# A change to a kernel

A Trainium2 kernel in Tile. Each change is traced through the code before it is run; then its result is given, and at the end why.

## The inputs

From the reference program:

~~~python
D_MODEL = 1024
BATCH = 1
SEQ = 1024
DEPTH = 1
PLE_DIM = 256
MLA_HEADS = 8
QK_NOPE = 64
QK_ROPE = 32
V_HEAD = 64
Q_LORA = 384
KV_LORA = 256
ROPE_THETA = 10000.0
Q_BLOCK = 128
SSM_WIDTH = 512
SSM_GROUP = 16
SSM_GROUPS = SSM_WIDTH // SSM_GROUP
SSM_STATE = 64
DT_MIN = 1e-3
DT_MAX = 1e-1
D_FF = 2816
LN_EPS = 1e-5
RMS_EPS = 1e-6
ALPHA = (2.0 * DEPTH) ** 0.25
BETA = (8.0 * DEPTH) ** -0.25
MLA_WIDTH = MLA_HEADS * V_HEAD
SPLIT_POINTS = (Q_LORA,
                Q_LORA + KV_LORA,
                Q_LORA + KV_LORA + QK_ROPE,
                Q_LORA + KV_LORA + QK_ROPE + SSM_WIDTH,
                Q_LORA + KV_LORA + QK_ROPE + SSM_WIDTH + D_MODEL)
IN_COLS = Q_LORA + KV_LORA + QK_ROPE + SSM_WIDTH + 2 * D_MODEL
kernel_name = "hybrid_mla_s5_macaron_deepnorm_encoder"
_first_inputs = setup_inputs
_narrow_inputs = setup_inputs
~~~

The reference program's inputs, by name, type and shape:

~~~text
x: float32 [1, 1024, 1024]
p: float32 [1, 1, 1024, 256]
ffn1_w1: float32 [1, 1024, 2816]
ffn1_w3: float32 [1, 1024, 2816]
ffn1_w2: float32 [1, 2816, 1024]
ln1_g: float32 [1, 1024]
ln1_b: float32 [1, 1024]
w_in: float32 [1, 1024, 3232]
q_norm_g: float32 [1, 384]
kv_norm_g: float32 [1, 256]
w_uq: float32 [1, 384, 8, 96]
w_uk: float32 [1, 256, 8, 64]
w_uv: float32 [1, 256, 8, 64]
w_o_attn: float32 [1, 512, 1024]
ssm_lam_re_f: float32 [1, 32, 64]
ssm_lam_im_f: float32 [1, 32, 64]
ssm_log_dt_f: float32 [1, 32]
ssm_b_re_f: float32 [1, 32, 64, 16]
ssm_b_im_f: float32 [1, 32, 64, 16]
ssm_c_re_f: float32 [1, 32, 16, 64]
ssm_c_im_f: float32 [1, 32, 16, 64]
ssm_lam_re_b: float32 [1, 32, 64]
ssm_lam_im_b: float32 [1, 32, 64]
ssm_log_dt_b: float32 [1, 32]
ssm_b_re_b: float32 [1, 32, 64, 16]
ssm_b_im_b: float32 [1, 32, 64, 16]
ssm_c_re_b: float32 [1, 32, 16, 64]
ssm_c_im_b: float32 [1, 32, 16, 64]
ssm_d: float32 [1, 32, 16]
w_glu: float32 [1, 512, 512]
w_o_ssm: float32 [1, 512, 1024]
w_out: float32 [1, 1024, 1024]
ln2_g: float32 [1, 1024]
ln2_b: float32 [1, 1024]
ffn2_w1: float32 [1, 1024, 2816]
ffn2_w3: float32 [1, 1024, 2816]
ffn2_w2: float32 [1, 2816, 1024]
ln3_g: float32 [1, 1024]
ln3_b: float32 [1, 1024]
ple_w_proj: float32 [1, 256, 1024]
ple_w_gate: float32 [1, 1024, 1024]
ln4_g: float32 [1, 1024]
ln4_b: float32 [1, 1024]
~~~

## The kernel

This version passes the check below. Parts that the changes do not touch are left out, as marked.

~~~python
from contextlib import ExitStack
from itertools import chain
import concourse.bass as bass
from concourse import mybir
from concourse.masks import make_identity
from concourse._compat import with_exitstack
F32 = mybir.dt.float32
F32R = mybir.dt.float32r
BF16 = mybir.dt.bfloat16
I32 = mybir.dt.int32
AF = mybir.ActivationFunctionType
ALU = mybir.AluOpType
AX = mybir.AxisListType
PSUM = bass.MemoryType.PSUM
DRAM = bass.MemoryType.DRAM
ALPHA = 2.0 ** 0.25
LN_EPS = 1e-5
RMS_EPS = 1e-6
D = 1024
NF = 22
# ... lines 21 to 28 stand in the diff
    enter = ctx.enter_context
    V, S, G, PE = nc.vector, nc.scalar, nc.gpsimd, nc.tensor
    cst = enter(tc.tile_pool(name="cst", bufs=1))
    wts = enter(tc.tile_pool(name="wts", bufs=3))
    xts = enter(tc.tile_pool(name="xts", bufs=4))
    sml = enter(tc.tile_pool(name="sml", bufs=4))
    dram = enter(tc.tile_pool(name="dram", bufs=1, space=DRAM))
    pup = enter(tc.tile_pool(name="pup", bufs=2, space=PSUM))
    pdn = enter(tc.tile_pool(name="pdn", bufs=4, space=PSUM))
    idt = cst.tile([128, 128], F32, name="idt")
    make_identity(nc, idt)
    def split(src, hi, lo):
        S.activation(hi, src, AF.Copy)
        V.tensor_tensor(out=lo, in0=src, in1=hi.bitcast(F32), op=ALU.subtract)
    def load_raw(src, n=1024):
        raw = wts.tile([128, n], F32, tag="raw", bufs=RAW, name="raw")
        nc.sync.dma_start(raw, src)
        return raw
    def wload(src, tag="u", pool=None, bufs=None, n=1024):
        pool = pool or wts
        raw = load_raw(src, n)
        hi = pool.tile([128, n], F32R, tag=tag + "h", bufs=bufs, name="whi")
        lo = pool.tile([128, n], F32R, tag=tag + "l", bufs=bufs, name="wlo")
        split(raw, hi, lo)
        return hi, lo
    def mm3(out, pairs):
        n, last = 0, 3 * len(pairs) - 1
        for (ah, al), (bh, bl) in pairs:
            for a, b in ((ah, bh), (ah, bl), (al, bh)):
                PE.matmul(out, lhsT=a, rhs=b, start=(n == 0), stop=(n == last))
                n += 1
    def xtiles():
        hi = [xts.tile([128, 8, 512], F32R, tag="x", name="xhi") for _ in range(2)]
        lo = [xts.tile([128, 8, 512], F32R, tag="x", name="xlo") for _ in range(2)]
        return hi, lo
    def up(ps, w, xT, h):
        wh, wl = w
        mm3(ps, [((wh[:, k * 128:k * 128 + 128], wl[:, k * 128:k * 128 + 128]),
                  (xT[0][h][:, k, :], xT[1][h][:, k, :])) for k in range(8)])
    def up_pair(ps, ws, xT, h):
        for k in range(8):
            ks = slice(k * 128, k * 128 + 128)
            for p, (wh, wl) in zip(ps, ws):
# ... lines 72 to 83 stand in the diff
                        op0=ALU.add, op1=ALU.mult)
        scratch = pool.tile([128, 1024], BF16, tag="s", bufs=2, name="scr")
        S.activation(scratch, a, AF.Square, bias=nm, accum_out=sq)
        V.tensor_scalar(out=v, in0=sq, scalar1=1.0 / D, scalar2=LN_EPS, op0=ALU.mult, op1=ALU.add)
        S.activation(sq, v, AF.Sqrt)
        V.reciprocal(y, sq)
        V.tensor_tensor(out=sq, in0=y, in1=y, op=ALU.mult)
        V.tensor_tensor(out=sq, in0=sq, in1=v, op=ALU.mult)
        V.tensor_scalar(out=sq, in0=sq, scalar1=-0.5, scalar2=1.5, op0=ALU.mult, op1=ALU.add)
        V.tensor_tensor(out=rs, in0=y, in1=sq, op=ALU.mult)
        if out is not None:
            cs = [slice(c, c + 512) for c in (0, 512)]
            for c in cs:
                V.scalar_tensor_tensor(out=a[:, c], in0=a[:, c], scalar=nm, in1=gt[:, c], op0=ALU.add, op1=ALU.mult)
            for c in cs:
                V.scalar_tensor_tensor(out=a[:, c], in0=a[:, c], scalar=rs, in1=bt[:, c], op0=ALU.mult, op1=ALU.add)
                nc.sync.dma_start(out[:, c], a[:, c])
            return
        V.tensor_tensor(out=nm, in0=nm, in1=rs, op=ALU.mult)
        S.activation(a, a, AF.Identity, bias=nm, scale=rs)
        G.tensor_tensor(out=a, in0=a, in1=gt, op=ALU.mult)
        V.tensor_tensor(out=a, in0=a, in1=bt, op=ALU.add)
    def transpose_in(a, j, xT, late):
        hi, lo = xT
        h, c = divmod(j, 4)
        cs = slice(c * 128, c * 128 + 128)
        n = 4 if late else 8
        for k0 in range(0, 8, n):
            t = (pdn if late else pup).tile([128, n * 128], F32, tag="dn" if late else "up", name="tln")
# ... lines 113 to 123 stand in the diff
            while ready:
                bring(True)
        for j, sums in steps:
            layer_norm(acc[j], sums, gt, bt, pool)
            ready.append(j)
            if len(ready) > lag:
                bring(False)
# ... lines 131 to 137 stand in the diff
                mm3(p, [((h[0][:, js], h[1][:, js]), (w[0][:, ns], w[1][:, ns]))
                        for h, w in zip(hs, ws)])
                a = acc[j][:, ns]
                if first or last:
                    V.scalar_tensor_tensor(out=a, in0=a, scalar=ALPHA if first else 1.0, in1=p,
                                           op0=ALU.mult, op1=ALU.add,
                                           accum_out=sums[:, n:n + 1] if last else None)
# ... lines 145 to 181 stand in the diff
    gbd = dram.tile([8, 128, 1024], F32, name="gbd")
    mbd = dram.tile([8, 128, 1024], F32, name="mbd")
    latd = dram.tile([6, 128, 1024], F32, name="latd")
    rmsd = dram.tile([2, 128, 1024], F32, name="rmsd")
    ud = dram.tile([4, 128, 1024], F32, name="ud")
    zd = dram.tile([4, 128, 1024], F32, name="zd")
    def half(state, h):
        for w, p in zip(*state):
            up(p[:, h * 512:h * 512 + 512], w, x1T, h)
    def begin(jobs):
        state = ([wload(A[src][m]) for src, m, _, _ in jobs],
                 [pup.tile([128, 1024], F32, tag="up", name="pg") for _ in jobs])
        half(state, 0)
        return state
    def project(ev, jobs, state=None):
        state = state or begin(jobs)
        half(state, 1)
        for (_, m, func, dst), p in zip(jobs, state[1]):
            o = ev.tile([128, 1024], F32, tag="ev", bufs=2, name="og")
            S.activation(o, p, func)
            nc.sync.dma_start(dst[m], o)
        return o
# ... lines 204 to 244 stand in the diff
    def latents(ev, tp):
        ones = tp.tile([128, 128], F32R, name="ones")
        G.memset(ones.bitcast(F32), 1.0)
        def t(tag, dt=F32):
            return tp.tile([128, 512], dt, tag=tag, name="r" + tag)
        for i, (m0, n) in enumerate(((0, 3), (3, 2))):
            tot = [t("t0"), t("t1")]
            for m in range(m0, m0 + n):
                o = project(ev, [("w_lat", m, AF.Copy, latd)])
                for h in range(2):
                    sq = tot[h] if m == m0 else t(f"t{2 + h}")
                    S.activation(sq, o[:, h * 512:h * 512 + 512], AF.Square)
# ... lines 257 to 261 left out
                p = pdn.tile([128, 512], F32, tag="dn", name="pms")
# ... lines 263 to 275 left out
    def attention(ap, ssm_out, second):
        Ps, qs, vts, pts, wq = {}, {}, {}, {}, []
        ap.tile([128, 1024], F32, tag="P", bufs=3, name="P0")
# ... lines 279 to 284 left out
        G.tensor_tensor(out=kr, in0=kr, in1=tab, op=ALU.mult)
# ... lines 286 to 291 left out
        def values(hd):
            w = wload(A["w_uv"][hd // 4], n=512)
            vt = bp.tile([128, 8, 512], F32R, tag="vt", bufs=1, name="vt")
            for j in range(8):
                p = pdn.tile([128, 512], F32, tag="dn", name="pv")
                js = slice(j * 128, j * 128 + 128)
# ... lines 298 to 303 left out
        def keys(pr):
            w = wload(A["w_uk"][pr], n=256)
            for h in range(2):
                sl = slice(h * 512, h * 512 + 512)
                p = pdn.tile([128, 512], F32, tag="dn", name="pk")
# ... lines 309 to 313 left out
        def queries(hd, h):
            e = hd % 2
            R = (even, odd)[e]
            if h == 0:
                wq[:] = wload(A["w_uq"][hd], n=384)
                qs[hd] = [ap.tile([128, 1024], F32R, tag=t, bufs=2, name=t) for t in ("qh", "ql")]
# ... lines 320 to 322 left out
            sl = slice(h * 512, h * 512 + 512)
            qh, ql = (q[:, sl] for q in qs[hd])
            p = pdn.tile([128, 512], F32, tag="dn", name="pq")
# ... lines 326 to 335 left out
        def weights(i):
            hd, n = divmod(i, 8)
# ... lines 338 to 340 left out
            cs = slice(n * 128, n * 128 + 128)
            p = pup.tile([128, 1024], F32, tag="up", name="ps")
            for h in range(2):
                sl = slice(h * 512, h * 512 + 512)
                mm3(p[:, sl], [((qh[r, cs], ql[r, cs]), (kh[r, sl], kl[r, sl]))])
            mx = sml.tile([128, 1], F32, tag="mx", name="mx")
            sm = sml.tile([128, 1], F32, tag="sm", name="sm")
            V.reduce_max(mx, p, axis=AX.X)
            V.tensor_scalar(out=mx, in0=mx, scalar1=-SCALE, scalar2=None, op0=ALU.mult)
            P = ap.tile([128, 1024], F32, tag="P", bufs=3, name="P")
            S.activation(P, p, AF.Exp, bias=mx, scale=SCALE, accum_out=sm)
            V.reciprocal(sm, sm)
            G.tensor_scalar(out=P, in0=P, scalar1=sm, scalar2=1.0, op0=ALU.mult, op1=ALU.mult)
            Ps[i] = P
# ... lines 355 to 363 stand in the diff
                tp = pdn.tile([128, 512], F32, tag="dn", name="tpp")
                for k in range(4):
                    PE.transpose(tp[:, k * 128:k * 128 + 128],
                                 P[:, (q * 4 + k) * 128:(q * 4 + k) * 128 + 128], idt)
                h, l = pts[i // 2][q]
                split(tp.rearrange("p (k n) -> p k n", k=4), h[:, :, cs], l[:, :, cs])
        def mix(i):
            hd, n = divmod(i, 4)
            pr, e = divmod(hd, 2)
            vt, pt = vts[hd // 4], pts.pop(i)
            p = pdn.tile([128, 512], F32, tag="dn", name="pov")
            c0 = (pr % 2) * 256 + e * 128
# ... lines 376 to 383 left out
            cs = slice(n * 256, n * 256 + 256)
            S.activation(Oh[r, pr, cs], o[r], AF.Copy)
            G.tensor_tensor(out=Ol[r, pr, cs], in0=o[r], in1=Oh[r, pr, cs].bitcast(F32), op=ALU.subtract)
        def ahead(i):
            hd, n = divmod(i, 8)
# ... lines 389 to 404 left out
        bp = second()
# ... lines 406 to 422 left out
    aside, left = ExitStack(), ExitStack()
    pool = lambda stack, name, **kw: stack.enter_context(
        tc.tile_pool(name=name, bufs=1, reuse_waits="tile", **kw))
    sp = pool(left, "s5")
    s5p = pool(left, "s5p")
    step = s5_branch(tc, A, ud, zd, sp, s5p, dram, pdn, idt)
# ... lines 429 to 435 left out
        for _ in range(1 if t in (0, 7) else 2):
            project(sp, [gates.pop(0)])
    last = next(step)
# ... lines 439 to 451 left out
    sh, sl_ = [shp.tile([128, 4, 1024], F32R, name=n) for n in ("sh", "sl")]
    with tc.tile_pool(name="s5z", bufs=1, reuse_waits="tile") as zp:
# ... lines 454 to 456 left out
        wg = [wload(A["w_glu"][i]) for i in range(2)]
# ... lines 458 to 469 left out
        for m in range(4):
            w = wg[m // 2]
            p = pup.tile([128, 1024], F32, tag="up", name="pglu")
            for h in range(2):
                cs = slice(h * 512, h * 512 + 512)
# ... lines 475 to 490 left out
    gt = []
    def ssm_out(ms):
        for mm in ms:
            w = wload(A["w_o_ssm"][mm])
            for m in (2 * mm, 2 * mm + 1):
                if m % 4 == 0:
                    gt[:] = [xts.tile([128, 4, 1024], F32, tag="x", name="gb")]
                    for i in range(4):
                        nc.sync.dma_start(gt[0][:, i, :], gbd[m + i])
                o = gt[0][:, m % 4, :]
                p = pup.tile([128, 1024], F32, tag="up", name="pyb")
                for h in range(2):
                    sl = slice(h * 512, h * 512 + 512)
                    mm3(p[:, sl], [(wk, (sh[:, k, sl], sl_[:, k, sl])) for k, wk in enumerate(slab4(w, m % 2))])
                    V.tensor_tensor(out=o[:, sl], in0=o[:, sl], in1=p[:, sl], op=ALU.mult)
                nc.sync.dma_start(mbd[m], o)
    mp = pool(left, "mla")
    def second():
        shs.close()
        return pool(aside, "mlb", side="right")
# ... lines 511 to 521 stand in the diff
            if m % 4 == 0:
                mg[:] = [xts.tile([128, 4, 1024], F32, tag="x", name="mg") for _ in range(2)]
                for t, src in zip(mg, (mbd, gad)):
                    for i in range(4):
                        nc.sync.dma_start(t[:, i, :], src[m + i])
            mb, ga = [t[:, m % 4, :] for t in mg]
            hh = fp.tile([128, 1024], F32R, tag="hh", bufs=HB, name="mh")
            hl = fp.tile([128, 1024], F32R, tag="hl", bufs=HB, name="ml")
            hs.append((hh, hl))
            p = pup.tile([128, 1024], F32, tag="up", name="pya")
            for h in range(2):
                sl = slice(h * 512, h * 512 + 512)
                mm3(p[:, sl], [(wk, (Oh[:, k, sl], Ol[:, k, sl])) for k, wk in enumerate(slab4(w, m % 2))])
# ... lines 535 to 537 left out
                split(t, hh[:, sl], hl[:, sl])
        def mix():
            todo = None
            for c0, c1 in ((0, 2), (2, 5), (5, 8)):
                hs, ws = [], []
                for m in range(c0, c1):
                    if m % 2 == 0:
                        w = wload(A["w_o_attn"][m // 2])
                    merge(m, w, hs, ws)
                if todo:
                    for step in down(acc, *todo, c0 == 2, False):
                        pass
                todo = hs, ws
# ... lines 551 to 597 stand in the diff
    V, S, G, PE = nc.vector, nc.scalar, nc.gpsimd, nc.tensor
    MUL, ADD, SUB = ALU.mult, ALU.add, ALU.subtract
    def tile(shape, tag, bufs=1, dt=F32):
        return pool.tile([128] + shape, dt, tag=tag, bufs=bufs, name=tag)
    def load(name, shape):
        t = tile(shape, name)
        nc.sync.dma_start(t, A[name])
        return t
    slots, room = {}, []
    def t32(name):
        if name not in slots:
            if not room:
                t = tile([16, 32], ("t2", "t3", "Xr")[len(slots) // 16])
# ... lines 611 to 615 left out
    def ts(out, a, s1, op0, s2=None, op1=None, eng=G):
# ... lines 617 to 625 left out
        G.tensor_scalar(out=w, in0=a, scalar1=s, scalar2=None, op0=op0)
        G.tensor_tensor(out=out, in0=w, in1=b, op=op1)
# ... lines 628 to 635 left out
        ts(q, z, 1.4426950408889634, MUL, MAGIC, ADD, eng=V)
        ts(q, q, MAGIC, SUB, eng=V)
# ... lines 638 to 640 left out
        ts(p, p, 1.0, ADD, eng=V)
        ts(q, q, 127.0, ADD, 0.0, ALU.max, eng=V)
        ts(q, q, 8388608.0, MUL, eng=V)
# ... lines 644 to 650 left out
    def sincos(sn, cs, x):
# ... lines 652 to 657 left out
        s0, c0, b0, h0 = t32("s0"), t32("c0"), t32("b0"), t32("h0")
# ... lines 659 to 662 left out
        ts(c0, p2, 1.0, ADD, eng=V)
# ... lines 664 to 692 left out
    dt, mag, sn, cs = t32("dt"), t32("mag"), t32("sn"), t32("cs")
# ... lines 694 to 737 left out
    for i, src in enumerate((Pr, Pi)):
# ... lines 739 to 771 left out
    def gen(t):
# ... lines 773 to 781 left out
        V.tensor_scalar(out=Vi, in0=Vi, scalar1=-1.0, scalar2=None, op0=MUL)
# ... lines 783 to 786 left out
            ps = pdn.tile([128, 512], F32, tag="dn", name="pw")
# ... lines 788 to 793 left out
        for src, o in zip((br, bi), bd):
# ... lines 795 to 797 left out
        pk = pdn.tile([128, 512], F32, tag="dn", name="pkx")
# ... lines 799 to 807 left out
        V.scalar_tensor_tensor(out=K[0:64, c], in0=eye[0:64, :], scalar=dsk[0:64, t:t + 1], in1=K[0:64, c],
                               op0=MUL, op1=ADD)
        nc.sync.dma_start(kd[t], K[0:64, :])
        M = tile([4, 128], "M", 2)
# ... lines 812 to 818 left out
    def scan(t, ops):
# ... lines 820 to 822 left out
            e = pdn.tile([128, 512], F32, tag="dn", name="pe")
# ... lines 824 to 830 left out
        t1, t2, t3, t4 = [tile([4, 128], f"t{i}") for i in range(4)]
# ... lines 832 to 840 left out
        X = x1, x3 = tile([4, 128], "Xr"), tile([4, 128], "Xi")
# ... lines 842 to 853 left out
    def read_out(t, ops, X):
        Vf, _, M, _ = ops
        yp = pdn.tile([128, 512], F32, tag="dn", name="py")
        for g in range(4):
            o = yp[:, g * 128:g * 128 + 128]
            PE.matmul(o, lhsT=M[:, g, :], rhs=U[:, 4 * t + g, :], start=True, stop=False)
            for i in range(2):
                last = PE.matmul(o, lhsT=Vf[i][:, g, :], rhs=X[i][:, g, :], start=False, stop=(i == 1))
# ... lines 862 to 875 left out
    for t in range(8):
        X = scan(t, ops)
        nxt = gen(t + 1) if t < 7 else None
        yield
        last = read_out(t, ops, X)
        ops = nxt
    yield last
def pack(inputs):
# ... lines 884 to 886 left out
    def slab(w):
        k, m = w.shape
        return w.reshape(k // 128, 128, m // 128, 128).transpose(2, 1, 0, 3).reshape(m // 128, 128, k)
    def slab2(w):
        t = slab(w)
        m, _, k = t.shape
        return t.reshape(m // 2, 2, 128, k).transpose(0, 2, 1, 3).reshape(m // 2, 128, 2 * k)
    def rows2(w):
        k, n = w.shape
        return w.reshape(k // 256, 2, 128, n).transpose(0, 2, 1, 3).reshape(k // 256, 128, 2 * n)
    x = a["x"][0]
    out["x"] = x
    out["xT"] = x.reshape(128, 2, 4, 8, 128).transpose(1, 4, 3, 2, 0).reshape(2, 128, 8, 512)
# ... lines 900 to 906 stand in the diff
    kr = w[:, 640:672]
    ks = np.concatenate([kr[:, 16:], kr[:, :16]], 1)
    out["w_lat"] = slab(np.concatenate([w[:, :640], ks, kr, kr, ks], 1))
    out["w_u"] = slab(w[:, 672:1184])
    out["w_ga"], out["w_gb"] = slab(w[:, 1184:2208]), slab(w[:, 2208:3232])
    out["norm_g"] = np.concatenate([a["q_norm_g"][0], a["kv_norm_g"][0]]).reshape(5, 128).T
    uq = a["w_uq"][0]
    cols = []
    for h in range(HEADS):
        n, r = uq[:, h, :64], uq[:, h, 64:]
        s = np.concatenate([r[:, 16:], r[:, :16]], 1)
        cols += [n, r, s] if h % 2 == 0 else [s, r, n]
# ... lines 919 to 964 left out
~~~

## The check

Each version is built for the chip and then run in the instruction-level simulator with its race detector on. The run must end, and the outputs must be finite and agree with the reference within bounds. A version can fail by a data race, a semaphore race, a deadlock, NaN or inf, wrong values, a read of memory that it has not written, or a refusal by the build. The simulator fills memory that was never written with NaN and refuses most reads of bytes that still belong to an earlier tile. Tile gives a tile its slot at its first write; tiles of one tag take their slots in the order in which the code first writes them, while other ready work may be reordered; a deadlock over slots is found when the kernel is built.

## Change 1, to the kernel above

~~~diff
--- before.py
+++ after.py
@@ -21,8 +21,10 @@
 HEADS = 8
 SCALE = 96.0 ** -0.5
 CH = 3
-HB = 4
+HB = 3
 RAW = 4
+NP = NF // 2
+DUOS = [(p, min(2, NP - p)) for p in range(0, NP, 2)]
 @with_exitstack
 def layer_kernel(ctx, tc, A):
     nc = tc.nc
@@ -72,12 +74,10 @@
                 for i, (a, b) in enumerate(((wh, xT[0]), (wh, xT[1]), (wl, xT[0]))):
                     PE.matmul(p, lhsT=a[:, ks], rhs=b[h][:, k, :],
                               start=(k == 0 and i == 0), stop=(k == 7 and i == 2))
-    def ln_params(g, b):
-        gt = cst.tile([128, D], F32, tag="lng", name="lng")
-        bt = cst.tile([128, D], F32, tag="lnb", name="lnb")
-        nc.sync.dma_start(gt, g.to_broadcast([128, D]))
-        nc.sync.dma_start(bt, b.to_broadcast([128, D]))
-        return gt, bt
+    def ln_params(t, g, b):
+        for i, src in enumerate((g, b)):
+            nc.sync.dma_start(t[:, i, :], src.to_broadcast([128, D]))
+        return t[:, 0, :], t[:, 1, :]
     def layer_norm(a, sums, gt, bt, pool, out=None):
         nm, sq, v, y, rs = [sml.tile([128, 1], F32, tag=f"ln{i}", name=f"ln{i}") for i in range(5)]
         V.tensor_scalar(out=nm, in0=sums[:, 0:1], scalar1=sums[:, 1:2], scalar2=-1.0 / D,
@@ -113,11 +113,50 @@
             for k in range(n):
                 PE.transpose(t[:, k * 128:k * 128 + 128], a[:, (k0 + k) * 128:(k0 + k) * 128 + 128], idt)
             split(t.rearrange("p (k n) -> p k n", k=n), hi[h][:, k0:k0 + n, cs], lo[h][:, k0:k0 + n, cs])
-    def norm_in(steps, acc, gt, bt, xT, pool, done=None, lag=3):
+    def blocks_of(xa, tb, tc_, td):
+        a, b = slice(0, 4), slice(4, 8)
+        return {1: [t[:, a, :] for t in xa], 2: [t[:, b, :] for t in xa],
+                6: [t[:, a, :] for t in tb], 5: [t[:, b, :] for t in tb],
+                7: [t[:, a, :] for t in tc_], 3: [t[:, b, :] for t in tc_],
+                4: [td[:, a, :], td[:, b, :]]}
+    def transpose_sums(a, j, X, pool):
+        (xa, tb, tc_, td), c = X, j % 4
+        cs = slice(c * 128, c * 128 + 128)
+        def turned(src):
+            t = pup.tile([128, 1024], F32, tag="up", name="tln")
+            for k in range(8):
+                PE.transpose(t[:, k * 128:k * 128 + 128], src[:, k * 128:k * 128 + 128], idt)
+            return t
+        def k8(t):
+            return t.rearrange("p (k n) -> p k n", n=128)
+        if j < 4:
+            t = turned(a[j])
+            split(k8(t), xa[0][:, :, cs], xa[1][:, :, cs])
+            return
+        l, r = slice(0, 512), slice(512, 1024)
+        t1 = turned(a[j - 4])
+        pool = pool[0]
+        o = pool.tile([128, 1024], F32, tag="v", bufs=4, name="xo")
+        S.activation(o, t1, AF.Copy)
+        t2 = turned(a[j])
+        p = pool.tile([128, 1024], F32, tag="v", bufs=4, name="xp")
+        V.tensor_tensor(out=p[:, r], in0=t2[:, l], in1=o[:, l], op=ALU.subtract)
+        V.tensor_tensor(out=p[:, l], in0=t2[:, r], in1=p[:, r], op=ALU.subtract)
+        split(k8(p), tb[0][:, :, cs], tb[1][:, :, cs])
+        q = pool.tile([128, 1024], F32, tag="v", bufs=4, name="xq")
+        S.activation(q[:, r], t2[:, r], AF.Copy)
+        V.tensor_tensor(out=q[:, l], in0=q[:, r], in1=t2[:, l], op=ALU.subtract)
+        G.tensor_tensor(out=o[:, l], in0=o[:, r], in1=p[:, l], op=ALU.subtract)
+        split(k8(q), tc_[0][:, :, cs], tc_[1][:, :, cs])
+        split(k8(o[:, l]), td[:, 0:4, cs], td[:, 4:8, cs])
+    def norm_in(steps, acc, gt, bt, xT, pool, done=None, lag=3, sums_in=None):
         ready = []
         def bring(late):
             j = ready.pop(0)
-            transpose_in(acc[j], j, xT, late)
+            if sums_in:
+                transpose_sums(acc, j, xT, sums_in)
+            else:
+                transpose_in(acc[j], j, xT, late)
             if done:
                 done(j)
         def finish():
@@ -131,7 +170,7 @@
         return finish
     def down(acc, hs, ws, first, last):
         for j in range(8):
-            sums = sml.tile([128, 2], F32, tag="sums", name="sums")
+            sums = sml.tile([128, 2], F32, tag="sums", bufs=8, name="sums")
             for n in range(2):
                 js, ns = slice(j * 128, j * 128 + 128), slice(n * 512, n * 512 + 512)
                 p = pdn.tile([128, 512], F32, tag="dn", name="pd")
@@ -145,37 +184,159 @@
                 else:
                     V.tensor_tensor(out=a, in0=a, in1=p, op=ALU.add)
             yield j, sums
-    def ffn(fp, acc, xT, w1, w3, w2, lead=None, between=None, after_first=None):
-        cuts = [0, 1] + list(range(1 + CH, NF + 1, CH))
-        for c0, c1 in zip(cuts, cuts[1:]):
-            hs, ws = [], []
-            for m in range(c0, c1):
-                a, b = lead() if m == 0 and lead else (wload(w1[m]), wload(w3[m]))
-                ws.append(wload(w2[m], "d", fp, CH))
-                pa = pup.tile([128, 1024], F32, tag="up", name="pa")
-                pb = pup.tile([128, 1024], F32, tag="up", name="pb")
-                hh = fp.tile([128, 1024], F32R, tag="hh", bufs=HB, name="hh")
-                hl = fp.tile([128, 1024], F32R, tag="hl", bufs=HB, name="hl")
-                hs.append((hh, hl))
-                for h in range(2):
-                    sl = slice(h * 512, h * 512 + 512)
-                    if m == 0 and lead:
-                        up_pair((pa[:, sl], pb[:, sl]), (a, b), xT, h)
-                    else:
-                        up(pa[:, sl], a, xT, h)
-                        up(pb[:, sl], b, xT, h)
-                    if m == 0 and h == 0 and between:
-                        between()
-                    s = fp.tile([128, 512], F32, tag="s", bufs=2, name="s")
-                    S.activation(s, pa[:, sl], AF.Silu)
-                    V.scalar_tensor_tensor(out=s, in0=s, scalar=0.5, in1=pb[:, sl],
-                                           op0=ALU.mult, op1=ALU.mult)
-                    split(s, hh[:, sl], hl[:, sl])
-            if c0 == 0 and after_first:
-                after_first()
-            for step in down(acc, hs, ws, c0 == 0, c1 == NF):
-                if c1 == NF:
-                    yield step
+    def prod(out, a, b, first):
+        n = 0
+        for k in range(4):
+            ks = slice(k * 128, k * 128 + 128)
+            for x, y in ((a[0], b[0]), (a[0], b[1]), (a[1], b[0])):
+                PE.matmul(out, lhsT=x[:, ks], rhs=y[:, k, :], start=(first and n == 0), stop=(n == 11),
+                          skip_group_check=True)
+                n += 1
+    def slabs_in(src, p):
+        return load_raw(src[p]), load_raw(src[p + NP])
+    def sums_of(fp, r1, r2, hl=None):
+        l, r = slice(0, 512), slice(512, 1024)
+        if hl is None:
+            hl = [wts.tile([128, 1024], F32R, tag=t, name=n) for t, n in (("uh", "whi"), ("ul", "wlo"))]
+            split(r1, *hl)
+        c = fp.tile([128, 1024], F32, tag="v", bufs=4, name="c")
+        V.tensor_tensor(out=c[:, r], in0=r2[:, l], in1=r2[:, r], op=ALU.add)
+        V.tensor_tensor(out=c[:, l], in0=c[:, r], in1=r1[:, l], op=ALU.subtract)
+        sh, sl = [wts.tile([128, 1024], F32R, tag=t, name=n) for t, n in (("uh", "shi"), ("ul", "slo"))]
+        split(c, sh, sl)
+        V.tensor_tensor(out=r2[:, l], in0=r1[:, l], in1=r2[:, l], op=ALU.subtract)
+        th, tl = [fp.tile([128, 1024], F32R, tag="v", bufs=4, name=n) for n in ("thi", "tlo")]
+        split(r2, th, tl)
+        V.tensor_tensor(out=r1[:, l], in0=r1[:, r], in1=c[:, l], op=ALU.subtract)
+        f = fp.tile([128, 1024], F32R, tag="v", bufs=4, name="fhl")
+        split(r1[:, l], f[:, l], f[:, r])
+        return {1: (hl[0][:, l], hl[1][:, l]), 2: (hl[0][:, r], hl[1][:, r]),
+                6: (sh[:, l], sl[:, l]), 5: (sh[:, r], sl[:, r]),
+                7: (th[:, l], tl[:, l]), 4: (th[:, r], tl[:, r]), 3: (f[:, l], f[:, r])}
+    def ffn_up(fp, X, w1, w3, hd, lead):
+        l, r = slice(0, 512), slice(512, 1024)
+        def big(name):
+            return fp.tile([128, 1024], F32, tag="a", bufs=8, name=name)
+        def product(A, B, left, right, d21, begun=None):
+            x, z = begun or start(A, B)
+            y = pup.tile([128, 512], F32, tag="up", name="py")
+            S.activation(left[:, l], x, AF.Copy)
+            prod(x, A[6], B[6], False)
+            V.tensor_tensor(out=left[:, l], in0=left[:, l], in1=z, op=ALU.add)
+            S.activation(left[:, r], x, AF.Copy)
+            prod(y, A[5], B[5], True)
+            S.activation(right[:, r], y, AF.Copy)
+            prod(x, A[7], B[7], False)
+            V.tensor_tensor(out=right[:, r], in0=right[:, r], in1=x, op=ALU.add)
+            prod(y, A[3], B[3], False)
+            V.tensor_tensor(out=left[:, r], in0=left[:, r], in1=y, op=ALU.add)
+            prod(x, A[4], B[4], False)
+            d21(x)
+        def banks():
+            return [pdn.tile([128, 512], F32, tag="dn", name=n) for n in ("px", "pz")]
+        def start(A, B):
+            x, z = banks()
+            prod(x, A[1], B[1], True)
+            prod(z, A[2], B[2], True)
+            return x, z
+        for p in range(NP):
+            begun = None, None
+            if p == 0:
+                rest, begun = lead(banks, start)
+                A1 = rest[0]()
+            else:
+                A1 = sums_of(fp, *slabs_in(w1, p))
+            s1, s2 = big("s1"), big("s2")
+            product(A1, X, s1, s2, lambda x: S.activation(s2[:, l], x, AF.Silu), begun[0])
+            S.activation(s1, s1, AF.Silu)
+            S.activation(s2[:, r], s2[:, r], AF.Silu)
+            A3 = rest[1]() if p == 0 else sums_of(fp, *slabs_in(w3, p))
+            e1, e2 = big("e1"), big("e2")
+            def times(x):
+                V.scalar_tensor_tensor(out=s2[:, l], in0=s2[:, l], scalar=0.5, in1=x, op0=ALU.mult, op1=ALU.mult)
+            product(A3, X, e1, e2, times, begun[1])
+            V.scalar_tensor_tensor(out=s1, in0=s1, scalar=0.5, in1=e1, op0=ALU.mult, op1=ALU.mult)
+            V.scalar_tensor_tensor(out=s2[:, r], in0=s2[:, r], scalar=0.5, in1=e2[:, r],
+                                   op0=ALU.mult, op1=ALU.mult)
+            c1, c2 = big("c1"), big("c2")
+            G.tensor_tensor(out=c1[:, l], in0=s1[:, r], in1=s2[:, r], op=ALU.add)
+            G.tensor_tensor(out=c1[:, r], in0=c1[:, l], in1=s1[:, l], op=ALU.subtract)
+            G.tensor_tensor(out=c2[:, l], in0=s1[:, l], in1=s1[:, r], op=ALU.subtract)
+            G.tensor_tensor(out=c2[:, r], in0=s2[:, l], in1=c1[:, r], op=ALU.subtract)
+            for i, t in ((1, s1[:, l]), (2, s2[:, l]), (4, s2[:, r]), (5, c1[:, l]), (6, c1[:, r]),
+                         (7, c2[:, l]), (3, c2[:, r])):
+                nc.sync.dma_start(hd[i - 1][p // 2][:, p % 2, :], t)
+    def ffn_down(fp, acc, hd, w2, homes):
+        W, ends = {}, {}
+        sums = [sml.tile([128, 2], F32, tag="sums", bufs=8, name="sums") for _ in range(8)]
+        def block(i, q):
+            p, n = DUOS[q]
+            t, o = (W[i], p) if p < 8 else (ends[i[0]], 3 * i[1] + p - 8)
+            return t[:, o:o + n, :]
+        def fetch(i):
+            if i[0] not in ends:
+                ends[i[0]] = homes["end", i[0]]("w2e", F32)
+            W[i] = homes[i]("w2w", F32)
+            for q in range(len(DUOS)):
+                p, n = DUOS[q]
+                nc.sync.dma_start(block(i, q), w2[i[0], i[1]][:, p:p + n, :])
+        X = [pdn.tile([128, 512], F32, tag="dn", name="pd") for _ in range(4)]
+        yt = []
+        count = {}
+        def add(out, j, n, ps, first, last):
+            a = acc[j][:, n * 512:n * 512 + 512]
+            if first or last:
+                V.scalar_tensor_tensor(out=a, in0=a, scalar=ALPHA if first else 1.0, in1=ps, op0=ALU.mult, op1=ALU.add,
+                                       accum_out=sums[j][:, n:n + 1] if last else None)
+            else:
+                V.tensor_tensor(out=a, in0=a, in1=ps, op=ALU.add)
+        b11, b12, b21, b22 = (0, 0), (0, 1), (1, 0), (1, 1)
+        stages = ((1, 0, True, [(0, 0, True, False)]), (5, 1, True, [(4, 1, True, False)]),
+                  (6, 0, False, [(0, 1, True, False)]), (3, 1, False, [(0, 1, False, True)]),
+                  (7, 0, False, [(4, 1, False, True)]), (2, 1, True, [(0, 0, False, True)]),
+                  (4, 0, False, [(4, 0, True, True)]))
+        want = {1: b11, 5: b12, 6: b22, 2: b21}
+        right = {1: b11, 5: b11, 6: b11, 3: b22, 7: b12, 2: b21, 4: b11}
+        less = {5: (b12, b11), 6: (b22, b11), 7: (b22, b12), 4: (b21, b11)}
+        for i, bank, fresh, reads in stages:
+            if i in want:
+                fetch(want[i])
+            if bank == 1 and fresh:
+                yy = [pup.tile([128, 1024], F32, tag="up", name="pdy") for _ in range(2)]
+                Y = [t[:, c:c + 512] for t in yy for c in (0, 512)]
+            P = Y if bank else X
+            held = []
+            for q, (p, n) in enumerate(DUOS):
+                h = load_raw(hd[i - 1][q].rearrange("p a b -> p (a b)")[:, 0:n * 512], n * 512)
+                w = block(right[i], q)
+                if i in less:
+                    x, y = (block(b, q) for b in less[i])
+                    V.tensor_tensor(out=w, in0=x, in1=y, op=ALU.subtract)
+                hh, hl = [wts.tile([128, 1024], F32R, tag=t, name=o) for t, o in (("uh", "hh"), ("ul", "hl"))]
+                wh, wl = [fp.tile([128, 1024], F32R, tag="v", bufs=4, name=o) for o in ("wh", "wl")]
+                split(h[:, 0:n * 512], hh[:, 0:n * 512], hl[:, 0:n * 512])
+                split(w, *[t[:, 0:n * 512].rearrange("p (a b) -> p a b", a=n) for t in (wh, wl)])
+                held.append((p, n, hh, hl, wh, wl))
+                if i == 4 and q == 4:
+                    continue
+                def part(t, first_p=held[0][0]):
+                    for p, n, hh, hl, wh, wl in held:
+                        for a in range(n):
+                            ts = slice(a * 512 + t * 128, a * 512 + t * 128 + 128)
+                            ws = slice(a * 512, a * 512 + 512)
+                            for m, (x, y) in enumerate(((hh, wh), (hh, wl), (hl, wh))):
+                                PE.matmul(P[t], lhsT=x[:, ts], rhs=y[:, ws], start=(fresh and p + a == 0 and m == 0),
+                                          stop=(p + a == NP - 1 and m == 2), skip_group_check=True)
+                for t in range(4):
+                    part(t)
+                    if q == len(DUOS) - 1:
+                        for j, nn, first, last in reads:
+                            add(None, j + t, nn, P[t], first, last)
+                        if i == 4:
+                            yield 4 + t, sums[4 + t]
+                held = []
+                if i == 4 and q < 4:
+                    yield q, sums[q]
     def tok(t):
         return t.rearrange("(p j) d -> j p d", j=8)
     gad = dram.tile([8, 128, 1024], F32, name="gad")
@@ -204,41 +365,85 @@
     gates = ([("w_gb", m, AF.Sigmoid, gbd) for m in range(8)]
              + [("w_ga", m, AF.Sigmoid, gad) for m in range(8)])
     x1d = dram.tile([8, 128, 1024], F32, name="x1d")
+    def xx(name, dt=F32R, shape=(128, 8, 512)):
+        return xts.tile(list(shape), dt, tag="x", name=name)
+    hd = dram.tile([7, 6, 128, 2, 512], F32, name="hd")
     with tc.tile_pool(name="f1", bufs=1, reuse_waits="tile") as fp:
-        acc = [fp.tile([128, 1024], F32, tag="acc", bufs=8, name="acc") for _ in range(8)]
-        xT = xtiles()
-        def lead():
+        def fx(name, dt=F32R, shape=(128, 8, 512)):
+            return fp.tile(list(shape), dt, tag="x", bufs=3, name=name)
+        xa, tb, tcs = [[f(n + e) for e in "hl"] for f, n in ((fx, "xa"), (xx, "tb"), (xx, "tc"))]
+        td = fx("td")
+        def lead(banks, start):
             ws = []
             for name in ("ffn1_w1", "ffn1_w3"):
-                raw = wts.tile([128, 1024], F32, tag="raw", bufs=RAW, name="raw")
+                raw = load_raw_tile()
                 hl = [wts.tile([128, 1024], F32R, tag=t, name=n) for t, n in (("uh", "whi"), ("ul", "wlo"))]
                 ws.append((raw, hl, A[name][0]))
             def part(c):
                 for raw, (hi, lo), src in ws:
                     nc.sync.dma_start(raw[:, c], src[:, c])
                     split(raw[:, c], hi[:, c], lo[:, c])
-            for h in range(2):
-                for k in range(8):
-                    if h == 0 and k == 0:
-                        part(slice(0, 256))
-                    if h == 0 and k == 2:
-                        part(slice(256, 1024))
-                    if k % 2 == 0:
-                        raw = fp.tile([128, 2, 512], F32, tag=("hh", "hl")[k // 2 % 2], bufs=HB, name="rawx")
-                    nc.sync.dma_start(raw[:, k % 2], A["xT"][h, :, k, :])
-                    split(raw[:, k % 2], xT[0][h][:, k, :], xT[1][h][:, k, :])
-            return [w[1] for w in ws]
-        ln = []
-        def load_acc():
-            for j in range(8):
-                nc.sync.dma_start(acc[j], tok(A["x"])[j])
-            ln.extend(ln_params(A["ln1_g"], A["ln1_b"]))
+            raws = [[None] * 4, [None] * 4]
+            def bring(h, kp):
+                raw = raws[h][kp] = fp.tile([128, 2, 512], F32, tag="a", bufs=8, name="rawx")
+                for i in range(2):
+                    nc.sync.dma_start(raw[:, i], A["xT"][h, :, 2 * kp + i, :])
+                return raw
+            part(slice(0, 256))
+            for kp in range(4):
+                raw = bring(0, kp)
+                for i in range(2):
+                    k = 2 * kp + i
+                    split(raw[:, i], xa[0][:, k, :], xa[1][:, k, :])
+                if kp == 0:
+                    part(slice(256, 1024))
+            B = blocks_of(xa, tb, tcs, td)
+            bk = [banks() for _ in range(2)]
+            for i, (x, y) in ((1, (0, 512)), (2, (512, 1024))):
+                n = 0
+                for k in range(4):
+                    ks = slice(x + k * 128, x + k * 128 + 128)
+                    for (o1, o2), (_, (wh, wl), _) in zip(bk, ws):
+                        o = o1 if i == 1 else o2
+                        for m, (u, v) in enumerate(((wh, 0), (wh, 1), (wl, 0))):
+                            PE.matmul(o, lhsT=u[:, ks], rhs=B[i][v][:, k, :], start=(k == 0 and m == 0),
+                                      stop=(k == 3 and m == 2), skip_group_check=True)
+            for kp in range(2):
+                bring(1, kp), bring(1, kp + 2)
+            r2 = [load_raw(A[n][NP]) for n in ("ffn1_w1", "ffn1_w3")]
+            t2s = []
+            for kp in range(2):
+                k = 2 * kp
+                t1, b21, b12, b22 = raws[0][kp], raws[0][kp + 2], raws[1][kp], raws[1][kp + 2]
+                V.tensor_tensor(out=t1, in0=b12, in1=t1, op=ALU.subtract)
+                t2 = fp.tile([128, 2, 512], F32, tag="v", bufs=4, name="t2")
+                V.tensor_tensor(out=t2, in0=b22, in1=t1, op=ALU.subtract)
+                split(t2, tb[0][:, k:k + 2, :], tb[1][:, k:k + 2, :])
+                t2s.append(t2)
+            for kp in range(2):
+                k = 2 * kp
+                t1, b21, b12, b22 = raws[0][kp], raws[0][kp + 2], raws[1][kp], raws[1][kp + 2]
+                split(t1, tb[0][:, k + 4:k + 6, :], tb[1][:, k + 4:k + 6, :])
+                G.tensor_tensor(out=b12, in0=b22, in1=b12, op=ALU.subtract)
+                G.tensor_tensor(out=b21, in0=b21, in1=t2s[kp], op=ALU.subtract)
+                split(b12, tcs[0][:, k:k + 2, :], tcs[1][:, k:k + 2, :])
+                split(b22, tcs[0][:, k + 4:k + 6, :], tcs[1][:, k + 4:k + 6, :])
+                split(b21, td[:, k:k + 2, :], td[:, k + 4:k + 6, :])
+            return [lambda i=i: sums_of(fp, ws[i][0], r2[i], ws[i][1]) for i in range(2)], bk
+        def load_raw_tile():
+            return wts.tile([128, 1024], F32, tag="raw", bufs=RAW, name="raw")
+        ffn_up(fp, blocks_of(xa, tb, tcs, td), A["ffn1_w1"], A["ffn1_w3"], hd, lead)
+        acc = [fp.tile([128, 1024], F32, tag="a", bufs=8, name="acc") for _ in range(8)]
+        homes = {(0, 0): fx, ("end", 0): fx, (0, 1): xx, (1, 1): xx, ("end", 1): xx, (1, 0): xx}
+        dn = ffn_down(fp, acc, hd, A["ffn1_w2"], homes)
+        for j in range(8):
+            nc.sync.dma_start(acc[j], tok(A["x"])[j])
         def spill(j):
             nc.sync.dma_start(x1d[j], acc[j])
-        steps = ffn(fp, acc, xT, A["ffn1_w1"], A["ffn1_w3"], A["ffn1_w2"], lead, None, load_acc)
-        first = next(steps)
+        first = next(dn)
+        ln = ln_params(fx("ln", F32, (128, 2, 1024)), A["ln1_g"], A["ln1_b"])
         x1T = xtiles()
-        finish = norm_in(chain([first], steps), acc, *ln, x1T, fp, spill)
+        finish = norm_in(chain([first], dn), acc, *ln, x1T, fp, spill)
         us = [("w_u", m, AF.Copy, ud) for m in range(4)]
         state = begin(us[:2])
         finish()
@@ -355,9 +560,8 @@
         def turn(i):
             P = Ps.pop(i)
             if i % 2 == 0:
-                where = [("pt0", "pt1"), ("lng", "lnb")][i % 4 // 2], ("pt0", "pt1")
-                pts[i // 2] = [[(bp if tag[0] == "p" else cst).tile([128, 4, 256], F32R, tag=tag, name="pt",
-                                                                    bufs=2 if tag[0] == "p" else 1)
+                where = [("pt0", "pt1"), ("ps0", "ps1")][i % 4 // 2], ("pt0", "pt1")
+                pts[i // 2] = [[bp.tile([128, 4, 256], F32R, tag=tag, name="pt", bufs=2 if tag[1] == "t" else 1)
                                 for tag in tags] for tags in where]
             cs = slice((i % 2) * 128, (i % 2) * 128 + 128)
             for q in range(2):
@@ -511,11 +715,13 @@
     Oh, Ol = attention(mp, ssm_out, second)
     left.close()
     aside.close()
+    x2d = dram.tile([8, 128, 1024], F32, name="x2d")
+    fa = enter(tc.tile_pool(name="fa", bufs=1, reuse_waits="tile"))
     with tc.tile_pool(name="f2", bufs=1, reuse_waits="tile") as fp:
-        acc = [fp.tile([128, 1024], F32, tag="acc", bufs=8, name="acc") for _ in range(8)]
+        acc = [fa.tile([128, 1024], F32, tag="a", bufs=8, name="acc") for _ in range(8)]
         for j in range(8):
             nc.sync.dma_start(acc[j], x1d[j])
-        gt, bt = ln_params(A["ln2_g"], A["ln2_b"])
+        gt, bt = ln_params(fp.tile([128, 2, 1024], F32, name="ln"), A["ln2_g"], A["ln2_b"])
         mg = []
         def merge(m, w, hs, ws):
             ws.append(wload(A["w_out"][m], "d", fp, CH))
@@ -551,47 +757,86 @@
             yield from down(acc, *todo, False, True)
         steps = mix()
         first = next(steps)
-        x2T = xtiles()
-        finish = norm_in(chain([first], steps), acc, gt, bt, x2T, fp)
-        gt, bt = ln_params(A["ln3_g"], A["ln3_b"])
-        steps = ffn(fp, acc, x2T, A["ffn2_w1"], A["ffn2_w3"], A["ffn2_w2"], None, finish)
-        first = next(steps)
-        x3T = xtiles()
-        finish = norm_in(chain([first], steps), acc, gt, bt, x3T, fp, lag=1)
-        gt, bt = ln_params(A["ln4_g"], A["ln4_b"])
-        pT = [wload(A["pT"][k], "h", fp, HB) for k in range(2)]
-        sums4 = []
-        for n in range(2):
-            ns = slice(n * 512, n * 512 + 512)
-            wg = [wload(A["ple_w_gate"][n, i], "d", fp, CH) if i > 2 else wload(A["ple_w_gate"][n, i])
-                  for i in range(4)]
-            wp = wload(A["ple_w_proj"][n], "d", fp, CH)
-            for j in range(8):
-                if n == 0 and j == 4:
-                    finish()
-                h, c = divmod(j, 4)
-                cs, js = slice(c * 128, c * 128 + 128), slice(j * 128, j * 128 + 128)
-                p = pdn.tile([128, 512], F32, tag="dn", name="pgate")
-                mm3(p, [((x3T[0][h][:, k, cs], x3T[1][h][:, k, cs]),
-                         tuple(w[:, (k % 2) * 512:(k % 2) * 512 + 512] for w in wg[k // 2]))
-                        for k in range(8)])
-                q = pdn.tile([128, 512], F32, tag="dn", name="pproj")
-                mm3(q, [((pT[k][0][:, js], pT[k][1][:, js]),
-                         tuple(w[:, k * 512:k * 512 + 512] for w in wp)) for k in range(2)])
-                s = fp.tile([128, 512], F32, tag="s", bufs=2, name="gs")
-                S.activation(s, p, AF.Sigmoid)
-                V.tensor_tensor(out=s, in0=s, in1=q, op=ALU.mult)
-                if n == 0:
-                    sums4.append(sml.tile([128, 2], F32, tag="sums4", bufs=8, name="sums4"))
-                V.scalar_tensor_tensor(out=acc[j][:, ns], in0=acc[j][:, ns], scalar=ALPHA, in1=s,
-                                       op0=ALU.mult, op1=ALU.add, accum_out=sums4[j][:, n:n + 1])
-                if n == 1:
-                    out = tok(A["out"])[j]
-                    if j > 5:
-                        layer_norm(acc[j], sums4[j], gt, bt, fp, out)
-                    else:
-                        layer_norm(acc[j], sums4[j], gt, bt, fp)
-                        nc.sync.dma_start(out, acc[j])
+        xa, tb = [[xx(n + e) for e in "hl"] for n in ("xa", "tb")]
+        X2, late = [xa, tb, None, None], [None]
+        def store(j):
+            nc.sync.dma_start(x2d[j], acc[j])
+        finish = norm_in(chain([first], steps), acc, gt, bt, X2, fp, store, 4, late)
+    fb = enter(tc.tile_pool(name="fb", bufs=1, reuse_waits="tile"))
+    class Both:
+        def tile(self, *args, **kw):
+            return (fa if kw.get("tag") == "a" else fb).tile(*args, **kw)
+    def x16(name, dt=F32R, shape=(128, 8, 512)):
+        return fb.tile(list(shape), dt, tag="x", bufs=3, name=name)
+    fp = Both()
+    late[0] = fp
+    X2[2:] = [[x16("tch"), x16("tcl")], x16("td")]
+    def lead2(banks, start):
+        rs = [slabs_in(A["ffn2_" + n], 0) for n in ("w1", "w3")]
+        hls, begun = [], []
+        for r1, _ in rs:
+            hl = [wts.tile([128, 1024], F32R, tag=t, name=n) for t, n in (("uh", "whi"), ("ul", "wlo"))]
+            split(r1, *hl)
+            hls.append(hl)
+            l, r = slice(0, 512), slice(512, 1024)
+            begun.append(start({1: [t[:, l] for t in hl], 2: [t[:, r] for t in hl]}, blocks_of(*X2)))
+        finish()
+        return [lambda i=i: sums_of(fp, *rs[i], hls[i]) for i in range(2)], begun
+    ffn_up(fp, blocks_of(*X2), A["ffn2_w1"], A["ffn2_w3"], hd, lead2)
+    acc = [fa.tile([128, 1024], F32, tag="a", bufs=8, name="acc") for _ in range(8)]
+    dn = ffn_down(fp, acc, hd, A["ffn2_w2"], {(0, 0): xx, ("end", 0): xx, (0, 1): xx, (1, 1): xx,
+                                               ("end", 1): x16, (1, 0): x16})
+    for j in range(8):
+        nc.sync.dma_start(acc[j], x2d[j])
+    first = next(dn)
+    gt, bt = ln_params(x16("ln", F32, (128, 2, 1024)), A["ln3_g"], A["ln3_b"])
+    x3T = [[f(n) for _ in range(2)] for f, n in ((xx, "xhi"), (x16, "xlo"))]
+    finish = norm_in(chain([first], dn), acc, gt, bt, x3T, fp, lag=2)
+    gt, bt = ln_params(x16("ln", F32, (128, 2, 1024)), A["ln4_g"], A["ln4_b"])
+    pq = xx("pq", F32R, (128, 4, 1024))
+    pT = []
+    for k in range(2):
+        split(load_raw(A["pT"][k]), pq[:, 2 * k, :], pq[:, 2 * k + 1, :])
+        pT.append((pq[:, 2 * k, :], pq[:, 2 * k + 1, :]))
+    sums4 = []
+    wq = xx("wq", F32R, (128, 4, 1024))
+    for n in range(2):
+        ns = slice(n * 512, n * 512 + 512)
+        def extra(i, src):
+            if n == 0:
+                hl = [fp.tile([128, 1024], F32R, tag="v", bufs=4, name=m) for m in ("whi", "wlo")]
+            else:
+                hl = [wq[:, 2 * i + e, :] for e in range(2)]
+            split(load_raw(src), *hl)
+            return hl
+        wg = [extra(0, A["ple_w_gate"][n, i]) if i > 2 else wload(A["ple_w_gate"][n, i]) for i in range(4)]
+        wp = extra(1, A["ple_w_proj"][n])
+        for j in range(8):
+            if n == 0 and j == 4:
+                finish()
+            h, c = divmod(j, 4)
+            cs, js = slice(c * 128, c * 128 + 128), slice(j * 128, j * 128 + 128)
+            p = pdn.tile([128, 512], F32, tag="dn", name="pgate")
+            mm3(p, [((x3T[0][h][:, k, cs], x3T[1][h][:, k, cs]),
+                     tuple(w[:, (k % 2) * 512:(k % 2) * 512 + 512] for w in wg[k // 2]))
+                    for k in range(8)])
+            q = pdn.tile([128, 512], F32, tag="dn", name="pproj")
+            mm3(q, [((pT[k][0][:, js], pT[k][1][:, js]),
+                     tuple(w[:, k * 512:k * 512 + 512] for w in wp)) for k in range(2)])
+            s = fp.tile([128, 512], F32, tag="s", bufs=2, name="gs")
+            S.activation(s, p, AF.Sigmoid)
+            V.tensor_tensor(out=s, in0=s, in1=q, op=ALU.mult)
+            if n == 0:
+                sums4.append(sml.tile([128, 2], F32, tag="sums", bufs=8, name="sums4"))
+            V.scalar_tensor_tensor(out=acc[j][:, ns], in0=acc[j][:, ns], scalar=ALPHA, in1=s,
+                                   op0=ALU.mult, op1=ALU.add, accum_out=sums4[j][:, n:n + 1])
+            if n == 1:
+                out = tok(A["out"])[j]
+                if j > 5:
+                    layer_norm(acc[j], sums4[j], gt, bt, fp, out)
+                else:
+                    layer_norm(acc[j], sums4[j], gt, bt, fp)
+                    nc.sync.dma_start(out, acc[j])
 MAGIC = 12582912.0
 def s5_branch(tc, A, ud, zd, keep, pool, dram, pdn, idt):
     nc = tc.nc
@@ -900,7 +1145,8 @@
     out["pT"] = a["p"][0, 0].reshape(128, 8, 2, 128).transpose(2, 3, 1, 0).reshape(2, 128, 1024)
     for f in ("ffn1", "ffn2"):
         out[f + "_w1"], out[f + "_w3"] = slab(a[f + "_w1"][0]), slab(a[f + "_w3"][0])
-        out[f + "_w2"] = a[f + "_w2"][0].reshape(NF, 128, 1024)
+        w2 = a[f + "_w2"][0].reshape(2, NP, 128, 2, 512)
+        out[f + "_w2"] = w2.transpose(0, 3, 2, 1, 4)
     for i in range(1, 5):
         out[f"ln{i}_g"], out[f"ln{i}_b"] = a[f"ln{i}_g"], a[f"ln{i}_b"]
     w = a["w_in"][0]
~~~

### Trace

1. The diff in order.
   - Constants: `HB` goes 4 to 3; `NP`=11; `DUOS` = (0,2),(2,2),(4,2),(6,2),(8,2),(10,1).
   - `ln_params` fills a passed tile. `blocks_of` and `transpose_sums` are new. `norm_in` gains `sums_in`. Tag `sums` gets 8 slots.
   - `ffn` becomes `prod`, `sums_of`, `ffn_up` and `ffn_down`: seven products, DRAM tile `hd`, and tags `a`(8), `v`(4), `x`, `uh/ul`(3), `raw`(4).
   - Phase f1 is rewritten with a new `lead` and `homes`.
   - `turn` uses `ps0/ps1` of `bp` in place of `lng/lnb`.
   - The second half adds pools `fa`, `fb`, class `Both`, DRAM `x2d`, and a new PLE tail.
   - `pack` lays w2 out as [2,2,128,11,512].

2. Algebra of the up products. `sums_of` gives c[r]=A21+A22=S1, c[l]=S1-A11=S2, r2[l]=A11-A21=S3, r1[l]=A12-S2=S4. `lead` gives T1=b12-b11, t2=b22-T1, b12:=b22-b12, b21:=b21-T2. In `product`, x goes P1, +P6, +P7, +P4, with P4 already negated by b21-T2. left[l]=P1+P2, left[r]=(P1+P6)+(P5+P3), right[r]=P5+(P1+P6+P7). These are the four blocks. `transpose_sums` at j=4 builds the same: p[r]=T1, p[l]=T2, q=(T3,B22), o[l]=B21-T2. The keys of `blocks_of` match the split targets.

3. Algebra of the down products, where right operands are overwritten in place. Stage 5 puts T1 in b11; stage 6 b22-T1=T2 in b11; stage 3 uses b22; stage 7 puts T3 in b12; stage 2 uses b21; stage 4 puts b21-T2 in b11. The DMA list matches: 1=s1[l], 2=s2[l], 4=s2[r], 5=c1[l], 6=c1[r], 7=c2[l], 3=c2[r]. Each acc half gets `ALPHA` once and `accum_out` at its last add: column 0 of j<4 in stage 2, column 1 in stage 3; for j>=4 in stages 4 and 7. The first yield is in stage 4, so `sums[0]` is whole.

4. PSUM. Does any `start` wipe a neighbour's written bits? The Trainium skill's page on PSUM says a first matmul clears the whole 2 KiB bank in its quadrants. `px`, `pz`, each `pd` and each half of `pdy` are separate banks, and `py` sits in its own `up` slot. Later matmuls with start=False meet set bits and add. Banks total 2*2+4=8. Reads between stages are ordinary tile accesses, which get semaphores.

5. Could `hd` be read unwritten? Pair 5 has only index 0 written (p=10). The read takes `[:, 0:n * 512]` with n=1, columns 0:512. `e2[:, l]` is never written, and only `e2[:, r]` is read. The ends tile holds offsets 0..2 for d half 0 and 3..5 for half 1; `block` with p=8,n=2 and p=10,n=1 stays inside them.

6. Held parts in stage 4: q=4 hits `continue` before `held = []`, so q=5 runs with two entries. That takes 2 of 3 `uh`, 2 of 3 `ul`, 4 of 4 `v`. q=3's tiles free by their own matmuls, so nothing loops. Yields are q=0..3, then 4..7, eight in all.

7. `x` slots in f1: fx holds xa(2), td; then b11, end0, ln. xts holds tb(2), tc(2); then b12, b22, end1, b21. x1T's first pair is written at lag 3, after stage 7 freed b12 and b22. Its second pair comes at bring(4), after step 7, when q=5 has freed b21 and end1. `begin` needs only half 0, that is j 0..3, already brought.

8. `x` slots in the second FFN: fb holds end1, b21, ln. With `lag=2`, bring(0) comes after the q=2 yield and writes lo[0] in fb, while b21 is still read at q=3 and end1 at q=4,5. Is this a cycle? The lo write waits for a slot. The q=3 work needs `raw`, `uh/ul`, `v`, b11, b21 and the four `pd` banks, none held by the transpose, which holds an `up` slot. Other ready work may pass, so q=3 subtracts, b21 frees and lo[0] proceeds. Even if end1's slot were the one awaited, q=4 and q=5 need nothing from lo[0]. hi[0] takes b12's or b22's slot. lo[1] comes at bring(4), after q=5's subtract. ln4 then waits for ln3, whose readers are all traced. No cycle.

9. `HB`=3 in `mix`: merges 2,3,4 are traced before the down of (0,2), so three more `hh` are asked for with two held. The `d` tag already has `CH`=3 in the same order, so merge 3 is held at the weights anyway. `down` needs only `pdn`, acc and the earlier hs/ws, so it runs first. Merges 5..7 need the down of (2,5), which has three live, exactly `HB`. Open slots close through reordering.

10. Closures. With `lag=4`, only bring(0..3) run before `fb` exists, and these return before `pool[0]`. `X2[2:] =` mutates the list held by `norm_in`; `late[0]` is set before `finish()`. `start` in `lead2` uses only xa, complete after bring(3). acc[0..3] stay readable until `finish`, ahead of `big("s1")`.

11. PLE tail: n=0 uses four `v` tiles; n=1 uses `wq` quarters 0..3. xts then holds hi0, hi1, pq, wq: 4. `sums4` shares tag `sums`, whose earlier eight were consumed inside `norm_in`.

12. Space in f1: wts 16384+24576=40960; xts 65536; f1 x 49152, a 32768, v 16384, s 4096 =102400. Sum 208896. idt 512, sml about 20*32+8*32+8*32=1152, giving 210560 of about 212,800. fa+fb equal f1. Any further constant tile would stand in omitted lines. Attention trades 8 KiB of `lng/lnb` for 8 KiB of `ps0/ps1`; the test `tag[1] == "t"` gives them one buffer each.

13. Operand legality: GpSimd ops in `transpose_sums` and `ffn_up` read o, p, s1, s2, c1, all SBUF. Vector ops have one PSUM input each: t2 with o, q with t2, left with z. The w2 packing, reshape(2,11,128,2,512) transposed to (f half, d half, 128, p, 512), agrees with the fetch.

14. Weighing: no certain fault found. The riskiest new access is the lo[0] write into the full `fb` tag at lag 2; it closes because the q=3 `V.tensor_tensor(out=w, in0=x, in1=y, ...)` depends on nothing the transpose holds. The remaining risks are that slot wait and the space margin. The forecast is a pass.

Verdict before the run: it passes the check (chance of passing: 77 in 100).

### Result

The version passed the check. It also gave the right result on a Trainium2 chip.

## Why change 1 passed

A near version deadlocked:

~~~text
DeadlockException: Deadlock detected!
Tile raw_13125 (needed by I-13126, InstDMACopy from kernel.py::47) is waiting for a slot of tag 'raw' (without tag= or offset=, a tile's tag is its name) of pool 'wts' (bufs=4); all of that tag's slots are held by raw_12734, raw_12736, raw_12738, raw_12740.
Tile s1_12954 (needed by I-12956, InstActivation from kernel.py::223) is waiting for a slot of tag 'a' of pool 'fa' (bufs=8); all of that tag's slots are held by acc_11612, acc_11613, acc_11614, acc_11615, acc_11616, acc_11617, acc_11618, acc_11619.
[cut]
~~~

From that version to this one:

~~~diff
--- before.py
+++ after.py
@@ -219,6 +219,6 @@
             return fp.tile([128, 1024], F32, tag="a", bufs=8, name=name)
         def product(A, B, left, right, d21, begun=None):
-            xy, z = begun or start(A, B)
-            x, y = xy[:, l], xy[:, r]
+            x, z = begun or start(A, B)
+            y = pup.tile([128, 512], F32, tag="up", name="py")
             S.activation(left[:, l], x, AF.Copy)
             prod(x, A[6], B[6], False)
@@ -234,11 +234,10 @@
             d21(x)
         def banks():
-            return (pup.tile([128, 1024], F32, tag="up", name="pxy"),
-                    pdn.tile([128, 512], F32, tag="dn", name="pz"))
+            return [pdn.tile([128, 512], F32, tag="dn", name=n) for n in ("px", "pz")]
         def start(A, B):
-            xy, z = banks()
-            prod(xy[:, l], A[1], B[1], True)
+            x, z = banks()
+            prod(x, A[1], B[1], True)
             prod(z, A[2], B[2], True)
-            return xy, z
+            return x, z
         for p in range(NP):
             begun = None, None
@@ -405,6 +404,6 @@
                 for k in range(4):
                     ks = slice(x + k * 128, x + k * 128 + 128)
-                    for (xy, z), (_, (wh, wl), _) in zip(bk, ws):
-                        o = xy[:, 0:512] if i == 1 else z
+                    for (o1, o2), (_, (wh, wl), _) in zip(bk, ws):
+                        o = o1 if i == 1 else o2
                         for m, (u, v) in enumerate(((wh, 0), (wh, 1), (wl, 0))):
                             PE.matmul(o, lhsT=u[:, ks], rhs=B[i][v][:, k, :], start=(k == 0 and m == 0),
~~~

The place most likely to break is `lead2`. It calls `start` for w1 and w3 before `finish()`, so both sets of open banks stay held while `finish()` transposes acc 4 to 7 through `turned`, which needs `up` slots of `pup`, and that tag has two.

In the near version `banks()` took one `up` tile, `pxy`, per call. Two calls held both slots. Each is released only after its `product`, which needs `B[6]`, `B[5]` and so on. Those blocks live in tiles completed by the same `finish()` transposes, so each side waits for the other.

The message does not name the `up` pair (it is cut). It shows what follows: `s1_12954` waits for tag `a`, held by eight acc tiles, which `transpose_sums` must still read. `raw_13125` waits for `raw`, whose slots are likely held by slabs of the stalled lead.

Here `return [pdn.tile([128, 512], F32, tag="dn", name=n) for n in ("px", "pz")]` puts the four early banks in the four `dn` slots, which `finish()` does not use. `y = pup.tile([128, 512], F32, tag="up", name="py")` comes in `product`, after `finish()` in code order. The rule, that a tag's slots go in code order and a slot cycle is refused, comes from the check's text and the message.

The trace in hindsight. The forecast was right, but its reasons only partly close the real risk. Step 10 saw that `start` needs only xa, and step 4 counted 2*2+4=8 banks with `py` in an `up` slot. Neither asked which PSUM slots stay held across `finish()`. Step 14 named the lo[0] write at lag 2 instead. That write does close: b21 is last read at q=3 and end1 at q=5, neither depending on lo[0].

The recount for f1 gives 208896+512+1152=210560, which leaves about 2,200 bytes of about 212,800. The pass settles the space doubt, which rested on omitted constants, and the slot waits of steps 8 and 9, where reordering was assumed. The chip run supports the values.

To carry over. When accumulation tiles are begun early, ahead of deferred transposes, list which PSUM tag's slots they hold until their last read. Then check that the deferred work, on which that read depends, does not need a slot of the same tag when they hold all of them.
